# A change to a kernel

A Trainium2 kernel in raw Bass. Each change is traced through the code before it is run; then its result is given, and at the end why.

## The inputs

From the reference program:

~~~python
D_MODEL = 1024
BATCH = 1
SEQ = 1024
DEPTH = 2
GRID_W = 64
CTX_LEN = 256
N_HEADS = 8
N_KV_HEADS = 2
HEAD_DIM = 64
GROUP = N_HEADS // N_KV_HEADS
ATTN_W = N_HEADS * HEAD_DIM
KV_W = N_KV_HEADS * HEAD_DIM
SHORT_W = 512
SHORT_K = 3
CONF_W = 512
CONF_K = 31
N_BRANCH = 3
Q_BLOCK = 128
ROPE_THETA = 10000.0
RMS_EPS = 1e-6
LN_EPS = 1e-5
SPLIT_SIZES = (ATTN_W, KV_W, KV_W, ATTN_W,
               SHORT_W, SHORT_W, SHORT_W, SHORT_W,
               CONF_W, CONF_W, CONF_W,
               N_BRANCH * D_MODEL)
D_IN = sum(SPLIT_SIZES)
K_LO = ATTN_W
V_HI = ATTN_W + 2 * KV_W
kernel_name = "hybrid_gqa_shortconv_conformer_dit_block"
_drawn_inputs = setup_inputs
def setup_inputs(seed: int = 0) -> dict:
    key = jax.random.key(seed)
    ks = jax.random.split(key, 24)
    f32 = jnp.float32
    beta = (8.0 * DEPTH) ** -0.25
    def nrm(k, shape, scale):
        return jax.random.normal(k, shape, f32) * scale
    return {
        "x": nrm(ks[0], (BATCH, SEQ, D_MODEL), 1.0),
        "c": nrm(ks[1], (BATCH, D_MODEL), 1.0),
        "ctx": nrm(ks[2], (BATCH, CTX_LEN, D_MODEL), 1.0),
        "c_ctx": nrm(ks[3], (D_MODEL,), 1.0),
        "w_mod": nrm(ks[4], (DEPTH, D_MODEL, 3 * D_MODEL), D_MODEL ** -0.5),
        "b_mod": nrm(ks[5], (DEPTH, 3 * D_MODEL), 0.02),
        "w_in": nrm(ks[6], (DEPTH, D_MODEL, D_IN), D_MODEL ** -0.5),
        "q_gain": 1.0 + nrm(ks[7], (DEPTH, HEAD_DIM), 0.02),
        "k_gain": 1.0 + nrm(ks[8], (DEPTH, HEAD_DIM), 0.02),
        "w_proj_attn": nrm(ks[9], (DEPTH, ATTN_W, D_MODEL), beta * ATTN_W ** -0.5),
        "w_short_conv": nrm(ks[10], (DEPTH, SHORT_K, SHORT_W), SHORT_K ** -0.5),
        "w_proj_short": nrm(ks[11], (DEPTH, SHORT_W, D_MODEL), beta * SHORT_W ** -0.5),
        "w_conf_dw": nrm(ks[12], (DEPTH, CONF_K, CONF_W), CONF_K ** -0.5),
        "b_conf_dw": nrm(ks[13], (DEPTH, CONF_W), 0.02),
        "conf_ln_g": 1.0 + nrm(ks[14], (DEPTH, CONF_W), 0.02),
        "conf_ln_b": nrm(ks[15], (DEPTH, CONF_W), 0.02),
        "w_proj_conf": nrm(ks[16], (DEPTH, CONF_W, D_MODEL), beta * CONF_W ** -0.5),
        "b_proj_conf": nrm(ks[17], (DEPTH, D_MODEL), 0.02),
        "w_out": nrm(ks[18], (DEPTH, D_MODEL, D_MODEL), beta * D_MODEL ** -0.5),
        "post_ln_g": 1.0 + nrm(ks[19], (DEPTH, D_MODEL), 0.02),
        "post_ln_b": nrm(ks[20], (DEPTH, D_MODEL), 0.02),
    }
def setup_inputs(seed=0):
    import zlib
    import numpy as np
    out = dict(_drawn_inputs(seed))
    spreads = {}
    factors = {'ctx': 8.0,
     'c_ctx': 6.027,
     'b_mod': 6.147,
     'q_gain': 8.0,
     'k_gain': 8.0,
     'b_conf_dw': 8.0,
     'conf_ln_g': 58.661,
     'conf_ln_b': 53.441,
     'b_proj_conf': 35.364}
    for name, (base, spread) in spreads.items():
        noise = np.random.default_rng([zlib.crc32(name.encode()), seed]).standard_normal(out[name].shape)
        drawn = base * np.exp(spread * noise) if base else spread * noise
        out[name] = __import__('jax').numpy.asarray(drawn.astype(out[name].dtype))
    for name, factor in factors.items():
        out[name] = (out[name] * factor).astype(out[name].dtype)
    return out
~~~

## The kernel

This version passes the check below. Parts that the changes do not touch are left out, as marked.

~~~python
from contextlib import ExitStack
import numpy as np
import concourse.bass as bass
from concourse import mybir
F32 = mybir.dt.float32
F32R = mybir.dt.float32r
ACT = mybir.ActivationFunctionType
ALU = mybir.AluOpType
AX_X = mybir.AxisListType.X
P = 128
D = 1024
KD = D // P
LAT, CTX = 1024, 256
TALL = LAT + CTX
NTOK = TALL // P
DEPTH = 2
# ... lines 17 to 20 left out
KW = W3 // P
# ... lines 22 to 28 left out
TL = [TALL] + [LAT] * (DEPTH - 1)
# ... lines 30 to 40 left out
N_G = 24
I_QKV, I_G, I_ZA, I_CONF, I_SHORT, I_ZC, I_M, I_OUT, NJ = 0, 6, 30, 34, 42, 58, 62, 86, 102
N_PRE = 8
J0 = [0, NJ + N_PRE]
GRP = 512
# ... lines 46 to 50 left out
O_K, O_Q0, O_KT0, O_KT1, O_Q1, O_Q2, O_Q3, O_V = range(8)
QKV_OPS = (O_K, O_Q0, O_Q1, O_Q2, O_Q3, O_V)
O_CMEAN, O_CVAR, N_OPS = 8, 9, 14
O_OMEAN, O_OVAR = (10, 12), (11, 13)
SLOT = (0, 1536)
TB = (3072, 3584)
FB = (0, 512)
PT0 = (1024, 3072)
S0 = 1536
# ... lines 60 to 63 left out
def chunks(n):
    return [(c, min(512, n - c)) for c in range(0, n, 512)]
# ... lines 66 to 69 left out
def group(l, g):
    return (0, GRP) if g == 0 else (GRP, TL[l] - GRP)
# ... lines 72 to 77 left out
def pieces(l, op):
    n = sum(len(op_cols(a, b)) for a in range(DEPTH) for b in range(N_OPS) if (a, b) < (l, op))
    return [(n + i, c, m) for i, (c, m) in enumerate(op_cols(l, op))]
# ... lines 81 to 89 left out
def is_gate(n):
    return tile_of(n)[1] < 0 or I_G <= tile_of(n)[1] < I_ZA
def jobs_of(n):
# ... lines 93 to 99 stand in the diff
    l, i = tile_of(n)
    if i < 0:
        return chunk_base(l) + i + 1
    return chunk_base(l) + sum(g <= i - I_G for g, _, _ in gate_chunks(l))
def att_units(l):
    u = [(t, g, 0, NTOK) for t in range(LAT // P) for g in range(NKV)]
    if TL[l] > LAT:
        u += [(t, g, LAT // P, CTX // P) for t in range(LAT // P, NTOK) for g in range(NKV)]
    return u
def unit_base(l):
    return sum(len(att_units(a)) for a in range(l))
def step_base(l):
    return sum(u[3] for a in range(l) for u in att_units(a))
def q_at(nk):
# ... lines 114 to 127 stand in the diff
    if nk == 2:
        return (0, 1, 2, 3) if kt == 1 else ()
    return {3: (0,), 5: (1,), 7: (2,), 8: (3,)}.get(kt, ())
def pt_table():
    out, n = {}, [0, 0]
    def put(key, bank):
        out[key] = (bank, n[bank])
        n[bank] += 1
    for l in range(DEPTH):
        U = att_units(l)
        put((l, "q", 0, 0), 0)
        put((l, "q", 1, 0), 1)
        for un, kt in steps_of(l):
            nk = U[un][3]
            put((l, "T", un, kt), kt % 2)
            if un + 2 < len(U) and kt == q_at(nk):
# ... lines 144 to 163 stand in the diff
    a, b = FILL[l][key]
    return range(a // 24, b // 24)
def done_tiles(l, key):
    ch = gate_chunks(l)
    return [ch[c][0] for c in done_chunks(l, key) if c + 1 == len(ch) or ch[c + 1][0] != ch[c][0]]
# ... lines 169 to 175 left out
def build(nc, hT_in, cvec, wmod, w8, w4, vecs, gains, rope, ident_in, outT):
    with ExitStack() as ctx:
# ... lines 178 to 211 left out
        stgP = [at(f"stgP{i}", [P, GRP], F32, rY + 4 * B5 + i * 2048) for i in range(N_PRE)]
# ... lines 213 to 220 left out
        Z = [at("Z0", [P, KD, GRP], F32, rX), at("Z1", [P, KD, TALL - GRP], F32, rX + KD * GRP * 4)]
# ... lines 222 to 244 left out
        ones = small("ones", [P, P])
# ... lines 246 to 259 left out
        PS = ctx.enter_context(nc.psum_tensor("PS", [P, 4096], F32))
        hT1 = nc.dram_tensor("hT1", [KD, P, TALL], F32, kind="Internal").ap()
        yAd = nc.dram_tensor("yAd", [KW, P, TALL], F32, kind="Internal").ap()
        graw = nc.dram_tensor("graw", [N_G, P, TALL], F32, kind="Internal").ap()
        tabs = nc.dram_tensor("tabs", [4, P, TALL], F32, kind="Internal").ap()
        def tbank(f, n):
            return PS[:, TB[f % 2]:TB[f % 2] + n]
# ... lines 267 to 284 left out
        s_pst = sem("early_gate_stored")
# ... lines 286 to 289 left out
        t_done = sem("piece_done")
# ... lines 291 to 307 left out
        s_vhi = sem("v_hi")
        s_khi = sem("k_hi")
        s_kv = sem("kv_ready")
# ... lines 311 to 315 left out
        s_s = sem("scores")
        s_nm = sem("neg_max")
# ... lines 318 to 338 left out
        s_lacc = sem("ln_square_added")
        s_csum = sem("ln_sum")
        s_dev = sem("ln_deviation")
        s_lsq = sem("ln_square")
        s_std = sem("ln_std")
        s_norm = sem("ln_normalised")
# ... lines 345 to 358 left out
        def _(sp):
            def load(n):
                l, i = tile_of(n)
                w = wide(i)
# ... lines 363 to 369 stand in the diff
                    sp.wait_ge(wsplit[n % 2], n // 2 * 2)
                sp.dma_start(wraw[n % 2][:, :w], src).then_inc(wland[n % 2], 16)
# ... lines 372 to 383 left out
            for l in range(DEPTH):
                j0 = J0[l]
                T = TL[l]
                for i in range(2, I_CONF):
                    load(j0 + i)
                    if l > 0 and i == 2:
                        for t, d in enumerate((0, 1, 4, 5)):
                            sp.wait_ge(s_norm, 20 * l)
# ... lines 392 to 443 left out
                src = hT_in if l == 0 else hT1
# ... lines 445 to 460 left out
        def _(pool):
# ... lines 462 to 489 left out
            for l in range(DEPTH):
# ... lines 491 to 512 left out
                units = att_units(l)
                ub = unit_base(l)
                def dup(un):
                    t, g, _, _ = units[un]
# ... lines 517 to 524 left out
                        qo[:, t, g * 4 * HD:(g + 1) * 4 * HD].rearrange("p (h u d) -> p h u d", h=4, u=1)
                        .broadcast_to([P, 4, 2, HD])).then_inc(s_qd, 1)
                def refill(key):
# ... lines 528 to 534 stand in the diff
                for i in range(4):
                    refill(("p", i))
                dup(3)
                for un, kt in steps_of(l):
                    if kt == q_at(units[un][3]) and un + 4 < len(units):
# ... lines 540 to 562 left out
        def _(pe):
            mmul = nc.tensor.matmul
# ... lines 565 to 600 left out
            def piece_wait(f):
                if f >= 2:
                    wait_piece(pe, f - 2)
# ... lines 604 to 609 left out
            def stat(l, op, src, which=(0, 1, 2)):
                for f, c, n in [p for i, p in enumerate(pieces(l, op)) if i in which]:
                    piece_wait(f)
                    mmul(tbank(f, n), ones[:], src[:, c:c + n], start=True, stop=True).then_inc(t_done, 1)
# ... lines 614 to 636 left out
            for l in range(DEPTH):
# ... lines 638 to 640 left out
                def to_tokens(op, i):
                    n = QKV_OPS.index(op)
                    pe.wait_ge(s_fc, 6 * l + n + 1)
                    turn_piece(l, op, i, lambda t: fc[n % 2][:, t * P:(t + 1) * P])
# ... lines 645 to 679 left out
                def gate_slice(key):
                    for pos in range(*FILL[l][key]):
                        g, c, m = gate_chunks(l)[pos // 24]
                        gate_matmul(j0 + I_G + g, xb + pos // 24, pos % 24, c, m)
                units = att_units(l)
                ub, sb = unit_base(l), step_base(l)
                order = steps_of(l)
                def q_fill(un):
                    bank, n = PT[l, "q", un, 0]
                    pe.wait_ge(s_qd, ub + un + 1)
# ... lines 690 to 694 left out
                    ins.then_inc(pt_done[bank], 1)
                def scores(un, h):
                    _, g, k0, nk = units[un]
# ... lines 698 to 704 stand in the diff
                        for a, x in enumerate((qTh, qTl)):
                            ins = mmul(PS[:, s0 + c:s0 + c + m], x[un % 2][:, h * P:(h + 1) * P],
                                       kT[:, g, k0 * P + c:k0 * P + c + m], start=(a == 0), stop=(a == 1))
                    ins.then_inc(s_s, 1)
# ... lines 709 to 716 left out
                def pv(step):
                    un, kt = order[step]
                    _, g, k0, nk = units[un]
# ... lines 720 to 722 left out
                    if kt == 0 and ub + un > 0:
                        pe.wait_ge(s_o, ub + un)
                    for a, x in enumerate((PTh, PTl)):
                        ins = mmul(PS[:, O0:O0 + 512], Vt[:, k0 + kt, g, :], x[b][:],
# ... lines 727 to 729 left out
                def next_q(un, kt, nk):
                    if un + 2 < len(units) and kt == q_at(nk):
                        q_fill(un + 2)
# ... lines 733 to 742 stand in the diff
                    scores(0, h)
                    if h == 3:
                        for f, _, _ in pieces(l, O_V):
                            wait_piece(pe, f)
                        q_fill(1)
                    gate_slice(("p", h))
                pe.wait_ge(s_kv, 3 * (l + 1))
                for step, (un, kt) in enumerate(order):
                    nk = units[un][3]
                    if kt == 0:
                        pe.wait_ge(s_pn, 4 * (ub + un + 1))
# ... lines 754 to 768 left out
                pe.wait_ge(s_o, ub + len(units))
                pe.wait_ge(f_free, xb + len(gate_chunks(l)))
# ... lines 771 to 785 left out
                def mean_inside(k):
                    if k in (2, 3, 5):
                        pe.wait_ge(s_csum, 6 * l + 1)
                        stat(l, O_CMEAN, e[4], ((2, 3, 5).index(k),))
                job(j0 + I_ZC + 3, T, Uh, Ul, mean_inside)
                def var_inside(k):
                    if k >= 1:
                        pe.wait_ge(s_csum, 6 * l + 2)
                        stat(l, O_CVAR, e[5], (k - 1,))
                for q in range(N_G):
                    before = None
                    if q == 0:
                        pe.wait_ge(s_yb, KW * (l + 1))
                    if q == 2:
                        before = var_inside
                    if q == 8:
                        before = lambda k: pe.wait_ge(s_ya, KW * l + k + 1)
                    if q == 16:
                        before = lambda k: pe.wait_ge(s_yc, KW * l + k + 1)
                    job(j0 + I_M + q, T, *((YAh, YAl) if q // 8 == 1 else (Yh, Yl)), before)
                def sums_inside(mean_job, var_job, j):
                    def hook(k):
                        if (j, k) == mean_job:
                            pe.wait_ge(s_csum, 6 * l + 3)
                            stat(l, O_OMEAN[0], e[4])
                        if (j, k) == var_job:
                            pe.wait_ge(s_csum, 6 * l + 4)
                            stat(l, O_OVAR[0], e[5])
                    return hook
                nxt = l + 1 < DEPTH
                c0, w = group(l, 0)
# ... lines 817 to 819 left out
                c0, w = group(l, 1)
                for j in range(KD):
                    job(j0 + I_OUT + KD + j, w, Mh, Ml, sums_inside((0, 3), (2, 1) if nxt else (3, 1), j), c0)
# ... lines 823 to 831 stand in the diff
                    for i in range(N_PRE):
                        for r in range(24):
                            if (i, r) == (0, 12):
# ... lines 835 to 844 stand in the diff
            act.wait_ge(s_c, 48)
            act.wait_ge(s_ones, 4)
            fn(csilu[:, :, 0:2], craw[:], ACT.Silu).then_inc(s_csilu, 1)
            def u_high_float(l, j, src, dst, c0, w):
                for a, m, who in segs(TALL):
                    lo, hi = max(a, c0), min(a + m, c0 + w)
                    if lo < hi:
                        ins = fn(dst[:, lo:hi], src[:, lo - c0:hi - c0], ACT.Identity,
# ... lines 853 to 855 left out
            for j in range(KD):
# ... lines 857 to 860 left out
                fn(Uh[:, j, :], hL[j][:], ACT.Copy).then_inc(s_ufp, 1)
            for l in range(DEPTH):
# ... lines 863 to 865 left out
                def evac(n):
                    wait_job(act, j0 + n)
                    if n >= 2:
                        act.wait_ge(t_done, last_piece(l, QKV_OPS[n - 2]) + 1)
                    Tn = qkv_width(l, n)
                    fn(fc[n % 2][:, :Tn], slot(n % 2, Tn), ACT.Copy).then_inc(sfree[n % 2], 1)
                    wait_slot(act, j0 + n)
                    act.sem_inc(s_fc, 1)
                def copy_pieces(op, dst, scale=1.0):
                    for f, c, n in pieces(l, op):
                        act.wait_ge(t_done, f + 1)
                        fn(dst[:, c:c + n], tbank(f, n), ACT.Copy, scale=scale).then_inc(t_free[f % 2], 1)
                    wait_piece(act, f)
                def square(op):
# ... lines 880 to 885 left out
                    fn(sq[:, :Tn], raw[i % 2][:, :Tn], ACT.Square).then_inc(s_sq, 1)
                def k_hi(g):
# ... lines 888 to 895 stand in the diff
                def gate_out(key):
                    for chunk in done_chunks(l, key):
                        x = xb + chunk
                        y = x - N_PRE * l
                        g, c, m = gate_chunks(l)[chunk]
                        act.wait_ge(f_done, x + 1)
                        if y >= 2:
                            act.wait_ge(s_gst[x % 2], y // 2 * 16)
                        fn(stg[x % 2][:, :m], PS[:, FB[x % 2]:FB[x % 2] + m], ACT.Copy).then_inc(f_free, 1)
                        act.wait_ge(f_free, x + 1)
                        act.dma_start(graw[g][:, c:c + m], stg[x % 2][:, :m]).then_inc(s_gst[x % 2], 16)
# ... lines 907 to 918 left out
                square(O_Q2)
                square(O_Q3)
# ... lines 921 to 927 stand in the diff
                    bank, n = PT[l, "q", un, 0]
                    act.wait_ge(pt_done[bank], n + 1)
                    fn(qTh[un % 2][:], PS[:, PT0[bank]:PT0[bank] + 512], ACT.Copy,
                       scale=HD ** -0.5).then_inc(pt_hi[bank], 1)
                def exps(un, h):
# ... lines 933 to 939 stand in the diff
                    act.wait_ge(s_pv, ub + un + 1)
# ... lines 941 to 946 stand in the diff
                    exps(0, h)
                    if h == 3:
                        q_hi(1)
                    gate_out(("p", h))
                before = None
                for step, (un, kt) in enumerate(steps_of(l)):
                    nk = units[un][3]
# ... lines 954 to 966 stand in the diff
                        gate_out(before)
                    before = (un, kt)
                o_copy(len(units) - 1)
                gate_out(before)
                gate_out(("e", 0))
                gate_out(("e", 1))
                for i in range(KW):
                    wait_job(act, j0 + I_ZA + i)
                    if i >= 2:
                        act.wait_ge(s_yaf, KW * l + i - 1)
                    fn(e[4 + i % 2][:, :T], slot(i % 2, T), ACT.Silu).then_inc(sfree[i % 2], 1)
                for p in range(2):
                    act.wait_ge(s_gst[p], 8 * (xb - N_PRE * l + len(gate_chunks(l))))
# ... lines 980 to 982 left out
                for i in range(KW):
# ... lines 984 to 986 left out
                    fn(e[0][:, :T], slot(0, T), ACT.Sigmoid).then_inc(sfree[0], 1)
# ... lines 988 to 993 left out
                for i in range(KW):
# ... lines 995 to 997 left out
                    fn(e[0][:, :T], slot(0, T), ACT.Copy).then_inc(sfree[0], 1)
# ... lines 999 to 1001 left out
                    fn(e[4][:, :T], slot(0, T), ACT.Silu).then_inc(sfree[0], 1)
                    act.wait_ge(s_ybf, KW * l + i + 1)
                    fn(Yh[:, i, :T], e[3][:, :T], ACT.Copy).then_inc(s_ybh, 1)
                def silu_z(i):
# ... lines 1006 to 1008 left out
                    fn(hc[:, i, :T], slot(i % 2, T), ACT.Silu).then_inc(sfree[i % 2], 1)
                def squares(first, srcs):
                    for n, s in enumerate(srcs):
                        act.wait_ge(s_dev, first + n + 1)
                        if n >= 2:
                            act.wait_ge(s_lacc, first + n - 1)
                        fn(e[n % 2][:, :T], s, ACT.Square).then_inc(s_lsq, 1)
                def mean(op, nt):
                    copy_pieces(op, e[4], float(KD) / nt)
                    act.sem_inc(s_mean, 1)
                def root(op, nt):
                    for f, c, n in pieces(l, op):
                        act.wait_ge(t_done, f + 1)
# ... lines 1022 to 1024 left out
                    act.sem_inc(s_std, 1)
# ... lines 1026 to 1031 left out
                def attn_hi(i):
                    act.wait_ge(s_yal[i % 2], 16 * (2 * l + i // 2 + 1))
                    fn(YAh[:, i, :T], e[i % 2][:, :T], ACT.Copy).then_inc(s_yah, 1)
                def conf_act(i):
                    act.wait_ge(s_norm, 20 * l + i + 1)
                    fn(cv[:, i, :T], cv[:, i, :T], ACT.Silu, scale=vec[:, l, V_CG + i:V_CG + i + 1],
                       bias=vec[:, l, V_CB + i:V_CB + i + 1]).then_inc(s_hact, 1)
                def conf_hi(i):
                    wait_job(act, j0 + I_M + 7)
                    act.wait_ge(s_ycf, KW * l + i + 1)
                    fn(Yh[:, i, :T], cv[:, i, :T], ACT.Copy).then_inc(s_ych, 1)
                def merged_hi(j):
                    act.wait_ge(s_mgf, KD * l + j + 1)
                    fn(Mh[:, j, :T], e[4 + j % 2][:, :T], ACT.Copy).then_inc(s_mgh, 1)
                wait_job(act, j0 + I_ZC + 3)
                for q in range(N_G):
                    act.wait_ge(s_gl[q % 2], 16 * (N_G // 2 * l + q // 2 + 1))
                    fn(e[2 + q % 2][:, :T], e[2 + q % 2][:, :T], ACT.Sigmoid).then_inc(s_sg, 1)
                    if q == 2:
                        root(O_CVAR, KW)
                    if q == 3:
                        attn_hi(0)
# ... lines 1054 to 1063 stand in the diff
                nxt = l + 1 < DEPTH
                if l == 0:
                    act.wait_ge(s_mod, 5)
                def scaled(g, j):
                    n = j0 + I_OUT + g * KD + j
                    c0, w = group(l, g)
                    wait_job(act, n)
                    if j >= 2:
                        act.wait_ge(s_z, KD * (2 * l + g) + j - 1)
                    for a, m, who in segs(T):
                        lo, hi = max(a, c0), min(a + m, c0 + w)
                        if lo < hi:
                            ins = fn(e[j % 2][:, lo:hi], PS[:, SLOT[n % 2] + lo - c0:SLOT[n % 2] + hi - c0], ACT.Copy,
                                     scale=mod[:, l, 2 * KD + j, who:who + 1])
                    ins.then_inc(sfree[n % 2], 1)
                def group_squares(g, js):
                    c0, w = group(l, g)
                    first = 20 * l + KW + KD * g
                    for j in js:
                        act.wait_ge(s_dev, first + j + 1)
                        if j >= 2:
                            act.wait_ge(s_lacc, first + j - 1)
                        fn(e[j % 2][:, c0:c0 + w], Z[g][:, j, :w], ACT.Square).then_inc(s_lsq, 1)
                def new_h(g, js):
                    c0, w = group(l, g)
                    done = KD * (2 * l + g)
                    for j in js:
                        act.wait_ge(s_norm, 20 * l + KW + KD * g + j + 1)
                        fn(Z[g][:, j, :w], Z[g][:, j, :w], ACT.Identity, scale=vec[:, l, V_PG + j:V_PG + j + 1],
                           bias=vec[:, l, V_PB + j:V_PB + j + 1]).then_inc(s_hn, 1)
                    for j in js:
                        act.wait_ge(s_hn, done + j + 1)
                        if nxt:
                            act.dma_start(hT1[j][:, c0:c0 + w], Z[g][:, j, :w]).then_inc(s_hst, 16)
                        else:
                            act.dma_start(outT[j][:, c0:c0 + w], Z[g][:, j, :w]).then_inc(s_outst, 16)
                def next_u(g, p):
# ... lines 1101 to 1104 left out
                    u_high_float(l + 1, 2 * p, Z[g][:, 2 * p, :], e[2], c0, w)
                    for j in (2 * p, 2 * p + 1):
                        act.wait_ge(s_um[j % 2], KD // 2 * (1 + g) + p + 1)
                        fn(Uh[:, j, c0:c0 + w], e[2 + j % 2][:, c0:c0 + w], ACT.Copy).then_inc(s_ufp, 1)
                def early_gate(i):
                    x = chunk_base(l + 1) - N_PRE + i
# ... lines 1111 to 1117 stand in the diff
                group_squares(0, range(4))
                scaled(1, 0)
                group_squares(0, range(4, KD))
                scaled(1, 1)
                if nxt:
                    root(O_OVAR[0], KD)
                    scaled(1, 2)
# ... lines 1125 to 1147 left out
                    next_u(1, 3)
                    act.wait_ge(s_pst, 16 * N_PRE)
                else:
# ... lines 1151 to 1163 stand in the diff
        @block.vector
        def _(dve):
            st = Steps(dve, c_dve)
            tt, stt, ts = nc.vector.tensor_tensor, nc.vector.scalar_tensor_tensor, nc.vector.tensor_scalar
# ... lines 1168 to 1173 left out
            def mod_col(turn):
                l, part = ((0, 2), (1, 0), (1, 1), (1, 2))[turn]
                dve.wait_ge(s_modtr, turn + 2)
                cols = PS[:, TB[0]:TB[0] + 512].rearrange("p (m a q w) -> p a q m w", m=4, a=2, q=2, w=32)
# ... lines 1178 to 1187 left out
            cols = PS[:, TB[0]:TB[0] + 512].rearrange("p (m q w) -> p q m w", m=4, q=4, w=32)
# ... lines 1189 to 1199 left out
            for j in range(KD):
# ... lines 1201 to 1204 left out
                tt(Ul[:, j, :], hL[j][:], Uh[:, j, :].bitcast(F32), ALU.subtract).then_inc(s_u, 1)
            for l in range(DEPTH):
# ... lines 1207 to 1237 left out
                def q_out(i):
                    def f(Tn):
                        tt(qo[:, :Tn // P, i * P:(i + 1) * P], qa[:, :Tn].rearrange("p (t c) -> p t c", c=P),
                           qb[:, :Tn].rearrange("p (t c) -> p t c", c=P), ALU.add).then_inc(s_q, 1)
                    return f
                def k_lo(g):
                    for i, (f, c, n) in enumerate(pieces(l, O_KT0 + g)):
                        dve.wait_ge(s_khi, 6 * l + 3 * g + i + 1)
                        tt(kT[HD:P, g, c:c + n], tbank(f, n)[HD:P], kT[HD:P, g, c:c + n].bitcast(F32),
# ... lines 1247 to 1261 stand in the diff
                k_lo(0)
                k_lo(1)
# ... lines 1264 to 1267 left out
                normed(2, T, e[4], e[5], q_out(1))
                mean_square(3, T)
# ... lines 1270 to 1276 stand in the diff
                    bank, n = PT[l, "q", un, 0]
                    dve.wait_ge(pt_hi[bank], n + 1)
                    stt(qTl[un % 2][:], PS[:, PT0[bank]:PT0[bank] + 512], HD ** -0.5, qTh[un % 2][:].bitcast(F32),
                        ALU.mult, ALU.subtract).then_inc(pt_free[bank], 1)
                def maxes(un, h):
# ... lines 1282 to 1288 stand in the diff
                    p, r = Pr[:, un % 2, h, :nk * P], ri[:, un % 2, h:h + 1]
                    dve.wait_ge(s_exp, x + 1)
# ... lines 1291 to 1294 left out
                def o_out(un):
                    t, g, _, _ = units[un]
                    dve.wait_ge(s_oc, ub + un + 1)
                    dst = qo[:, t, g * 4 * HD:(g + 1) * 4 * HD].rearrange("p (a q) -> p a q", q=P)
                    hi, lo = (x.rearrange("p (a b q) -> p a b q", a=2, b=2)
                              for x in (PS[0:HD, O0:O0 + 512], ob[HD:P]))
                    for b in range(2):
# ... lines 1302 to 1307 stand in the diff
                        norm(0, h - 1)
                q_lo(1)
                norm(0, 3)
                for step, (un, kt) in enumerate(steps_of(l)):
                    nk = units[un][3]
# ... lines 1313 to 1315 left out
                    tt(PTl[b][:], PS[:, PT0[bank]:PT0[bank] + 512], PTh[b][:].bitcast(F32),
                       ALU.subtract).then_inc(pt_free[bank], 1)
                    if un > 0 and kt == 1:
                        o_out(un - 1)
# ... lines 1320 to 1330 stand in the diff
                    if i >= 2:
                        dve.wait_ge(s_yast[i % 2], 16 * (2 * l + 1))
                    wait_slot(dve, j0 + I_ZA + i)
                    tt(e[2 + i % 2][:, :T].rearrange("p (t c) -> p t c", c=P), qo[:, :T // P, i * P:(i + 1) * P],
                       e[4 + i % 2][:, :T].rearrange("p (t c) -> p t c", c=P), ALU.mult).then_inc(s_yaf, 1)
                tap_at = [0]
                def conv_taps(count):
                    for s in range(tap_at[0], tap_at[0] + count):
# ... lines 1339 to 1344 left out
                        if s % len(TAPS) == len(TAPS) - 1:
                            dve.sem_inc(s_conv, 1)
# ... lines 1347 to 1349 left out
                dve.wait_ge(s_pad, sum(len(segs(t)) + 1 for t in TL[:l + 1]))
                for i in range(KW):
# ... lines 1352 to 1358 left out
                    dve.sem_inc(sfree[1], 1)
# ... lines 1360 to 1373 left out
                for i in range(KW):
# ... lines 1375 to 1399 left out
                    tt(Yl[:, i, :T], e[3][:, :T], Yh[:, i, :T].bitcast(F32), ALU.subtract).then_inc(s_yb, 1)
# ... lines 1401 to 1403 left out
                def add_square(j, first, c0, w):
                    dve.wait_ge(s_lsq, first + j + 1)
                    total, x = e[5][:, c0:c0 + w], e[j % 2][:, c0:c0 + w]
                    if j == 0:
                        nc.vector.tensor_copy(total, x).then_inc(s_lacc, 1)
                    else:
                        dve.wait_ge(s_lacc, first + j)
                        tt(total, total, x, ALU.add).then_inc(s_lacc, 1)
# ... lines 1412 to 1414 left out
                dve.sem_inc(s_csum, 1)
                dve.wait_ge(s_mean, 3 * l + 1)
                for i in range(KW):
                    tt(cv[:, i, :T], cv[:, i, :T], e[4][:, :T], ALU.subtract).then_inc(s_dev, 1)
# ... lines 1419 to 1421 left out
                dve.wait_ge(s_lacc, 20 * l + KW)
                dve.sem_inc(s_csum, 1)
                def conf_norm(i):
                    tt(cv[:, i, :T], cv[:, i, :T], e[4][:, :T], ALU.mult).then_inc(s_norm, 1)
                def conf_out(i):
                    dve.wait_ge(s_hact, KW * l + i + 1)
                    wait_slot(dve, j0 + I_ZC + i)
                    tt(cv[:, i, :T], cv[:, i, :T], hc[:, i, :T], ALU.mult).then_inc(s_ycf, 1)
                def attn_lo(i):
                    dve.wait_ge(s_yah, KW * l + i + 1)
                    tt(YAl[:, i, :T], e[i % 2][:, :T], YAh[:, i, :T].bitcast(F32), ALU.subtract).then_inc(s_ya, 1)
                def conf_lo(i):
                    dve.wait_ge(s_ych, KW * l + i + 1)
                    tt(Yl[:, i, :T], cv[:, i, :T], Yh[:, i, :T].bitcast(F32), ALU.subtract).then_inc(s_yc, 1)
                def merged_lo(j):
                    dve.wait_ge(s_mgh, KD * l + j + 1)
                    tt(Ml[:, j, :T], e[4 + j % 2][:, :T], Mh[:, j, :T].bitcast(F32), ALU.subtract).then_inc(s_mg, 1)
                for q in range(N_G):
                    branch, j = divmod(q, KD)
# ... lines 1441 to 1446 stand in the diff
                    elif branch == 1:
                        tt(tmp, y, gate, ALU.mult).then_inc(sfree[n % 2], 1)
                    else:
# ... lines 1450 to 1453 left out
                    dve.sem_inc(s_gp, 1)
                    if branch == 1:
                        st.done(tt(ACC[:, j, :T], ACC[:, j, :T], tmp, ALU.add))
                    elif branch == 2:
# ... lines 1458 to 1471 stand in the diff
                nxt = l + 1 < DEPTH
                def z_sum(g, j):
                    c0, w = group(l, g)
                    done = KD * (2 * l + g)
                    wait_slot(dve, j0 + I_OUT + g * KD + j)
                    dve.wait_ge(s_hin[j], 16 * (2 * l + g + 2))
                    stt(Z[g][:, j, :w], e[2 + j % 2][:, c0:c0 + w], ALPHA, e[j % 2][:, c0:c0 + w], ALU.mult,
                        ALU.add).then_inc(s_z, 1)
                    dve.wait_ge(s_z, done + j + 1)
                    total = e[4][:, c0:c0 + w]
                    if j == 1:
                        st.done(tt(total, Z[g][:, 0, :w], Z[g][:, 1, :w], ALU.add))
                    elif j > 1:
                        st.done(tt(total, total, Z[g][:, j, :w], ALU.add))
                    if j == KD - 1:
                        dve.sem_inc(s_csum, 1)
                def deviations(g, js):
                    c0, w = group(l, g)
                    first = 20 * l + KW + KD * g
                    for j in js:
                        tt(Z[g][:, j, :w], Z[g][:, j, :w], e[4][:, c0:c0 + w], ALU.subtract).then_inc(s_dev, 1)
                        if j >= 1:
                            add_square(j - 1, first, c0, w)
                    if j == KD - 1:
                        add_square(j, first, c0, w)
                        dve.wait_ge(s_lacc, first + KD)
                        dve.sem_inc(s_csum, 1)
                def normalised(g, js):
                    c0, w = group(l, g)
                    for j in js:
                        tt(Z[g][:, j, :w], Z[g][:, j, :w], e[4][:, c0:c0 + w], ALU.mult).then_inc(s_norm, 1)
                def next_u(g, p):
# ... lines 1504 to 1508 left out
                    for j in (2 * p, 2 * p + 1):
                        dve.wait_ge(s_ufp, KD * (1 + g) + j + 1)
                        tt(Ul[:, j, c0:c0 + w], e[2 + j % 2][:, c0:c0 + w], Uh[:, j, c0:c0 + w].bitcast(F32),
                           ALU.subtract).then_inc(s_u, 1)
# ... lines 1513 to 1519 left out
                if nxt:
# ... lines 1521 to 1525 left out
                    normalised(0, range(4, KD))
                    z_sum(1, 3)
                    next_u(0, 2)
                    next_u(0, 3)
                    for j in range(4, KD):
                        z_sum(1, j)
# ... lines 1532 to 1542 stand in the diff
                    for p in range(4):
                        if p < 3:
                            normalised(1, (2 * p + 2, 2 * p + 3))
                        next_u(1, p)
                else:
                    normalised(1, range(KD))
# ... lines 1549 to 1565 left out
def kernel(**inputs):
# ... lines 1567 to 1569 left out
    w8, w4, vecs, gains = [], [], [], []
# ... lines 1571 to 1604 left out
~~~

## The check

Each version is built for the chip and then run in the instruction-level simulator with its race detector on. The run must end, and the outputs must be finite and agree with the reference within bounds. A version can fail by a data race, a semaphore race, a deadlock, NaN or inf, wrong values, a read of memory that it has not written, or a refusal by the build. The simulator fills memory that was never written with NaN and refuses most reads of bytes that still belong to an earlier tile.

## Change 1, to the kernel above

~~~diff
--- before.py
+++ after.py
@@ -93,7 +93,7 @@
     l, i = tile_of(n)
     return l * ((NJ - N_G) // 2) + (i - (N_G if i >= I_ZA else 0)) // 2 + 1
 def gate_chunks(l):
-    return [(g, c, m) for g in range(N_G) for c, m in chunks(TL[l]) if l == 0 or g >= N_PRE or c >= GRP]
+    return [(g, c, m) for g in range(N_G) for c, m in chunks(TL[l]) if l == 0 or g < N_G - N_PRE or c >= GRP]
 def chunk_base(l):
     return sum(len(gate_chunks(a)) for a in range(l)) + (N_PRE if l > 0 else 0)
 def chunks_until(n):
@@ -114,14 +114,16 @@
     return 5 if nk > 2 else 1
 def heads_at(nk, kt):
     if nk == 2:
-        return (0, 1, 2) if kt == 0 else (3,)
+        return (0, 1, 2, 3) if kt == 0 else ()
     return (kt // 2,) if kt % 2 == 0 and kt < 8 else ()
 def exps_at(nk, kt):
     if nk == 2:
-        return (0, 1, 2) if kt == 0 else (3,)
+        return (0, 1, 2, 3) if kt == 0 else ()
     return (kt // 2,) if kt % 2 == 1 and kt < 8 else ()
 def score_at(h, nk):
-    return S0 + (512 * (h % 3) if nk == 2 else 0)
+    return S0 + (256 * h if nk == 2 else 0)
+def with_bank(h, nk):
+    return h | 1 if nk == 2 else h
 def steps_of(l):
     return [(un, kt) for un, u in enumerate(att_units(l)) for kt in range(u[3])]
 def norms_at(nk, kt):
@@ -144,20 +146,23 @@
                 put((l, "q", un + 2, 0), 0 if nk > 2 else 1)
     return out
 PT = pt_table()
-SLICE_LAT = {0: (4, 8, 4, 6, 4, 6, 4, 8, 8, 8), 1: (2, 6, 2, 5, 2, 5, 2, 6, 6, 6)}
-SLICE_CTX = (10, 20)
+SLICE_LAT = {0: (4, 9, 4, 7, 4, 7, 4, 9, 9, 9), 1: (2, 7, 2, 6, 2, 5, 2, 6, 6, 6)}
+SLICE_CTX = (12, 22)
 def fill_table(l):
-    points = [(("a", i), 36) for i in range(3)] + [(("p", i), 24) for i in range(4)]
+    points = [(("a", i), n) for i, n in enumerate((32, 32, 12, 20))] + [(("p", i), 24) for i in range(4)]
     for un, kt in steps_of(l):
         points.append(((un, kt), SLICE_LAT[l][kt] if att_units(l)[un][3] > 2 else SLICE_CTX[kt]))
     points.append((("e", 0), 24))
-    total = 24 * len(gate_chunks(l))
-    out, at = {}, 0
+    cols = [m for _, _, m in gate_chunks(l) for _ in range(24)]
+    out, at, used, want = {}, 0, 0, 0
     for key, n in points:
-        out[key] = (at, at + n)
-        at += n
-    assert at < total, (at, total)
-    out["e", 1] = (at, total)
+        want += 512 * n
+        first = at
+        while used + cols[at] <= want:
+            used += cols[at]
+            at += 1
+        out[key] = (first, at)
+    out["e", 1] = (at, len(cols))
     return out
 FILL = [fill_table(l) for l in range(DEPTH)]
 def done_chunks(l, key):
@@ -363,7 +368,7 @@
                 if w == W3:
                     src = w4[l, i - I_M]
                 elif i < 0:
-                    src = w8[l, I_G + N_PRE + i]
+                    src = w8[l, I_G + N_G + i]
                 else:
                     src = w8[l, i if i < I_M else N_WIN + (i - I_OUT) % KD]
                 if n >= 2:
@@ -528,7 +533,7 @@
                     for g in done_tiles(l, key):
                         split(j0 + I_G + g + 2)
                 dup(0)
-                for i in range(3):
+                for i in range(4):
                     refill(("a", i))
                 dup(1)
                 dup(2)
@@ -698,7 +703,7 @@
                     bank, n = PT[l, "q", un, 0]
                     pe.wait_ge(pt_free[bank], n + 1)
                     s0 = score_at(h, nk)
-                    before = 4 * (ub + un) + (max(h - 2, 0) if nk == 2 else h)
+                    before = 4 * (ub + un) + (0 if nk == 2 else h)
                     if before > 0:
                         pe.wait_ge(s_exp, before)
                     for c, m in chunks(nk * P):
@@ -733,10 +738,12 @@
                 wait_slot(pe, j0 + 4)
                 gate_slice(("a", 0))
                 gate_slice(("a", 1))
-                for i in range(3):
-                    to_tokens(O_V, i)
+                to_tokens(O_V, 0)
+                to_tokens(O_V, 1)
                 q_fill(0)
                 gate_slice(("a", 2))
+                to_tokens(O_V, 2)
+                gate_slice(("a", 3))
                 wait_slot(pe, j0 + 5)
                 pe.wait_ge(s_kv, 3 * l + 2)
                 for h in range(4):
@@ -823,9 +830,6 @@
                 def last_mean():
                     pe.wait_ge(s_csum, 6 * l + 5)
                     stat(l, O_OMEAN[1], e[4])
-                def last_var():
-                    pe.wait_ge(s_csum, 6 * l + 6)
-                    stat(l, O_OVAR[1], e[5])
                 if nxt:
                     wait_slot(pe, j0 + NJ - 2)
                     pe.wait_ge(s_u, 2 * KD)
@@ -835,10 +839,18 @@
                                 last_mean()
                             gate_matmul(J0[l + 1] - N_PRE + i, chunk_base(l + 1) - N_PRE + i, r, 0, GRP)
                         if i == 3:
-                            last_var()
+                            pe.wait_ge(s_csum, 6 * l + 6)
+                            stat(l, O_OVAR[1], e[5])
                 else:
                     last_mean()
-                    last_var()
+                    (f, c, n), = pieces(l, O_OVAR[1])
+                    piece_wait(f)
+                    for j in range(KD):
+                        pe.wait_ge(s_lsq, 20 * l + KW + KD + j + 1)
+                        ins = mmul(tbank(f, n), ones[:], e[j % 4][:, c:c + n], start=(j == 0), stop=(j == KD - 1))
+                        if j < KD - 4:
+                            ins.then_inc(s_lacc, 1)
+                    ins.then_inc(t_done, 1)
         @block.scalar
         def _(act):
             fn = nc.scalar.activation
@@ -888,8 +900,8 @@
                     for f, c, n in pieces(l, O_KT0 + g):
                         act.wait_ge(t_done, f + 1)
                         fn(kT[:, g, c:c + n], tbank(f, n), ACT.Copy).then_inc(s_khi, 1)
-                def v_hi():
-                    for f, c, n in pieces(l, O_V):
+                def v_hi(which):
+                    for f, c, n in [pieces(l, O_V)[i] for i in which]:
                         act.wait_ge(t_done, f + 1)
                         fn(Vt[:, c // P:(c + n) // P, :, 0:HD],
                            tbank(f, n).rearrange("p (t g d) -> p t g d", g=NKV, d=HD), ACT.Copy).then_inc(s_vhi, 1)
@@ -921,7 +933,7 @@
                 evac(5)
                 gate_out(("a", 0))
                 gate_out(("a", 1))
-                v_hi()
+                v_hi((0, 1))
                 units = att_units(l)
                 ub, sb = unit_base(l), step_base(l)
                 def q_hi(un):
@@ -933,7 +945,7 @@
                     g, nk = un % 2, units[un][3]
                     s0 = score_at(h, nk)
                     m = 4 * g + h
-                    act.wait_ge(s_nm, 4 * (ub + un) + h + 1)
+                    act.wait_ge(s_nm, 4 * (ub + un) + with_bank(h, nk) + 1)
                     fn(Pr[:, g, h, :nk * P], PS[:, s0:s0 + nk * P], ACT.Exp, bias=nm[:, m:m + 1],
                        accum_out=rs[:, g, h:h + 1]).then_inc(s_exp, 1)
                 def o_copy(un):
@@ -941,6 +953,8 @@
                     fn(ob[HD:P], PS[HD:P, O0:O0 + 512], ACT.Copy).then_inc(s_oc, 1)
                 q_hi(0)
                 gate_out(("a", 2))
+                v_hi((2,))
+                gate_out(("a", 3))
                 act.wait_ge(s_q, 4 * (l + 1))
                 act.wait_ge(s_kv, 3 * (l + 1))
                 for h in range(4):
@@ -954,13 +968,13 @@
                     bank, n = PT[l, "T", un, kt]
                     act.wait_ge(pt_done[bank], n + 1)
                     fn(PTh[(sb + step) % 3][:], PS[:, PT0[bank]:PT0[bank] + 512], ACT.Copy).then_inc(pt_hi[bank], 1)
-                    if un > 0 and kt == 1:
-                        o_copy(un - 1)
                     if nk > 2 and un + 2 < len(units) and kt == q_at(nk):
                         q_hi(un + 2)
                     if un + 1 < len(units):
                         for h in exps_at(nk, kt):
                             exps(un + 1, h)
+                    if un > 0 and kt == 1:
+                        o_copy(un - 1)
                     if nk == 2 and un + 2 < len(units) and kt == q_at(nk):
                         q_hi(un + 2)
                     if before is not None:
@@ -1054,10 +1068,10 @@
                         attn_hi(1)
                     if q in (6, 7):
                         attn_hi(q - 4)
-                    if 4 <= q < 8:
-                        conf_act(q - 4)
-                    if 11 <= q < 15:
-                        conf_hi(q - 11)
+                    if 5 <= q < 9:
+                        conf_act(q - 5)
+                    if 12 <= q < 16:
+                        conf_hi(q - 12)
                     if q > 16:
                         merged_hi(q - 17)
                 merged_hi(KD - 1)
@@ -1111,7 +1125,7 @@
                     act.wait_ge(f_done, x + 1)
                     fn(stgP[i][:], PS[:, FB[x % 2]:FB[x % 2] + GRP], ACT.Copy).then_inc(f_free, 1)
                     act.wait_ge(f_free, x + 1)
-                    act.dma_start(graw[i][:, :GRP], stgP[i][:]).then_inc(s_pst, 16)
+                    act.dma_start(graw[N_G - N_PRE + i][:, :GRP], stgP[i][:]).then_inc(s_pst, 16)
                 for j in range(KD):
                     scaled(0, j)
                 mean(O_OMEAN[0], KD)
@@ -1151,13 +1165,20 @@
                     scaled(1, 2)
                     root(O_OVAR[0], KD)
                     scaled(1, 3)
+                    scaled(1, 4)
                     new_h(0, range(4))
-                    scaled(1, 4)
+                    scaled(1, 5)
                     new_h(0, range(4, KD))
-                    for j in range(5, KD):
+                    for j in range(6, KD):
                         scaled(1, j)
                     mean(O_OMEAN[1], KD)
-                    group_squares(1, range(KD))
+                    c0, w = group(l, 1)
+                    first = 20 * l + KW + KD
+                    for j in range(KD):
+                        act.wait_ge(s_dev, first + j + 1)
+                        if j >= 4:
+                            act.wait_ge(s_lacc, first + j - 3)
+                        fn(e[j % 4][:, c0:c0 + w], Z[1][:, j, :w], ACT.Square).then_inc(s_lsq, 1)
                     root(O_OVAR[1], KD)
                     new_h(1, range(0, 4))
                     new_h(1, range(4, KD))
@@ -1247,15 +1268,15 @@
                            ALU.subtract).then_inc(t_free[f % 2], 1)
                     wait_piece(dve, f)
                     dve.sem_inc(s_kv, 1)
-                def v_lo():
-                    for i, (f, c, n) in enumerate(pieces(l, O_V)):
+                def v_lo(which):
+                    for i in which:
+                        f, c, n = pieces(l, O_V)[i]
                         dve.wait_ge(s_vhi, 3 * l + i + 1)
                         tt(Vt[:, c // P:(c + n) // P, :, HD:P].rearrange("p t g d -> p (t g) d"),
                            tbank(f, n).rearrange("p (h d) -> p h d", d=HD),
                            Vt[:, c // P:(c + n) // P, :, 0:HD].rearrange("p t g d -> p (t g) d").bitcast(F32),
                            ALU.subtract).then_inc(t_free[f % 2], 1)
                     wait_piece(dve, f)
-                    dve.sem_inc(s_kv, 1)
                 mean_square(0, TALL)
                 normed(0, TALL, e[0], e[1], k_out)
                 mean_square(1, T)
@@ -1270,7 +1291,7 @@
                 mean_square(4, T)
                 normed(3, T, e[4], e[5], q_out(2))
                 normed(4, T, e[4], e[5], q_out(3))
-                v_lo()
+                v_lo((0, 1))
                 units = att_units(l)
                 ub, sb = unit_base(l), step_base(l)
                 def q_lo(un):
@@ -1282,7 +1303,7 @@
                     g, nk = un % 2, units[un][3]
                     s0 = score_at(h, nk)
                     m = 4 * g + h
-                    dve.wait_ge(s_s, 4 * (ub + un) + h + 1)
+                    dve.wait_ge(s_s, 4 * (ub + un) + with_bank(h, nk) + 1)
                     nc.vector.reduce_max(nm[:, m:m + 1], PS[:, s0:s0 + nk * P], AX_X, negate=True).then_inc(s_nm, 1)
                 def norm(un, h):
                     x, nk = 4 * (ub + un) + h, units[un][3]
@@ -1302,6 +1323,8 @@
                         ins = tt(dst[b * HD:(b + 1) * HD], hi[:, :, b], lo[:, :, b], ALU.add)
                     ins.then_inc(s_o, 1)
                 q_lo(0)
+                v_lo((2,))
+                dve.sem_inc(s_kv, 1)
                 for h in range(4):
                     maxes(0, h)
                     if h > 0:
@@ -1320,11 +1343,13 @@
                     if un + 1 < len(units):
                         for h in heads_at(nk, kt):
                             maxes(un + 1, h)
-                    if un + 2 < len(units) and kt == q_at(nk):
+                    if nk > 2 and un + 2 < len(units) and kt == q_at(nk):
                         q_lo(un + 2)
                     if un + 1 < len(units):
                         for h in norms_at(nk, kt):
                             norm(un + 1, h)
+                    if nk == 2 and un + 2 < len(units) and kt == q_at(nk):
+                        q_lo(un + 2)
                 o_out(len(units) - 1)
                 dve.wait_ge(s_o, ub + len(units))
                 for i in range(KW):
@@ -1441,6 +1466,8 @@
                     n = j0 + I_M + q
                     wait_job(dve, n)
                     dve.wait_ge(s_sg, N_G * l + q + 1)
+                    if q == KD:
+                        dve.wait_ge(s_norm, 20 * l + KW)
                     y, gate, tmp = slot(n % 2, T), e[2 + q % 2][:, :T], e[4 + q % 2][:, :T]
                     if branch == 0:
                         tt(ACC[:, j, :T], y, gate, ALU.mult).then_inc(sfree[n % 2], 1)
@@ -1458,14 +1485,17 @@
                         tt(tmp, ACC[:, j, :T], tmp, ALU.add).then_inc(s_mgf, 1)
                     if q == 2:
                         inverse_std(3 * l, 0, T)
-                    if 3 <= q < 7:
-                        conf_norm(q - 3)
+                    if q == 3:
+                        attn_lo(0)
+                        attn_lo(1)
+                    if q in (6, 7):
+                        attn_lo(q - 4)
                     if 4 <= q < 8:
-                        attn_lo(q - 4)
-                    if 7 <= q < 11:
-                        conf_out(q - 7)
-                    if 11 <= q < 15:
-                        conf_lo(q - 11)
+                        conf_norm(q - 4)
+                    if 8 <= q < 12:
+                        conf_out(q - 8)
+                    if 12 <= q < 16:
+                        conf_lo(q - 12)
                     if q > 16:
                         merged_lo(q - 17)
                 merged_lo(KD - 1)
@@ -1532,11 +1562,20 @@
                 else:
                     z_sum(1, 2)
                     inverse_std(3 * l + 1, *group(l, 0))
-                    normalised(0, range(KD))
-                    for j in range(3, KD):
+                    z_sum(1, 3)
+                    normalised(0, range(4))
+                    z_sum(1, 4)
+                    normalised(0, range(4, KD))
+                    for j in range(5, KD):
                         z_sum(1, j)
                 dve.wait_ge(s_mean, 3 * l + 3)
-                deviations(1, range(KD))
+                if nxt:
+                    deviations(1, range(KD))
+                else:
+                    c0, w = group(l, 1)
+                    for j in range(KD):
+                        tt(Z[1][:, j, :w], Z[1][:, j, :w], e[4][:, c0:c0 + w], ALU.subtract).then_inc(s_dev, 1)
+                    dve.wait_ge(s_dev, 20 * l + KW + 2 * KD)
                 inverse_std(3 * l + 2, *group(l, 1))
                 if nxt:
                     normalised(1, range(2))
~~~

### Trace

1. The hunks in order.
 - `gate_chunks`: layer 1 now omits the first 512 columns of gates 16..23, formerly 0..7.
 - `heads_at`, `exps_at`, `score_at`, `with_bank`: context units (nk = 2) take four heads at kt 0. Scores sit at 1536 + 256h, two heads per PSUM bank.
 - `SLICE_*`, `fill_table`: slices counted in columns, four "a" points.
 - SP `load`, ACT `early_gate`: `w8` index and `graw` index follow the new gates.
 - Pool: `refill` over four "a" keys.
 - PE: `scores` waits on `s_exp` differently; V piece 2 moves after slice a2; the last variance is accumulated straight from `e[j % 4]`.
 - ACT: `v_hi(which)`, the `s_nm` threshold in `exps`, `o_copy` after the exps, conf steps one later, last-layer squares over four buffers.
 - DVE: `v_lo(which)`, the `s_s` threshold in `maxes`, `q_lo` order, an `s_norm` wait at q == 8, attn/conf order, last-layer deviations.

2. Gate chunks. Layer 0 has 24 × 3 = 72. Layer 1 has 16 × 2 + 8 = 40. `chunk_base(1)` = 72 + 8 = 80. Early tile i = -8 loads `w8[1, I_G + 16]`, and `early_gate(0)` stores `graw[16]`; i = -1 gives gate 23. The names match the omitted set. The final `s_gst` wait in layer 1 is 8 × (80 - 8 + 40) = 896, which is 56 stores of 16 per parity, and y runs 72..111. Consistent.

3. Does `cols[at]` run off the end? Layer 0 totals 24 × 24 × 1280 columns, 1440 units of 512. The points total 96 + 96 + 16 × 66 + 4 × 34 + 24 = 1408. Layer 1: 960 against 96 + 96 + 16 × 44 + 24 = 920. Both stay short, so `out["e", 1]` takes the rest.

4. V pieces. PE order is a0, a1, V0, V1, q0, a2, V2, a3. ACT order is a0, a1, `v_hi((0, 1))`, `q_hi(0)`, a2, `v_hi((2,))`, a3. DVE order is `v_lo((0, 1))`, `q_lo(0)`, `v_lo((2,))`, `dve.sem_inc(s_kv, 1)`. V2 needs the bank of V0, which `v_lo((0, 1))` frees first. The final `wait_piece` on V2 covers V0, of the same parity, and the earlier call covers V1. `s_kv` still rises by three per layer. The order agrees on all three engines. Pool completes its four "a" refills from work that PE performs before `q_fill(1)`, so `dup(1)` is not starved by them.

5. Context scores inside one bank. Heads 0 and 1 occupy 1536..2047, heads 2 and 3 occupy 2048..2559. The Trainium skill's PSUM page says two engines must not touch one bank and quadrant together, reads included. With `with_bank`, `maxes(un, 0)` waits for head 1's scores, and `exps(un, 0)` waits for head 1's maximum. A new unit's scores wait for every exp of the unit before. The start flag of head 1 clears bits and not data, and head 0's group is complete by then. For bank safety the waits hold.

6. Do those stronger waits still match the issue order? The schedule lists use the nk of the current unit, while `exps` and `maxes` look up the nk of their own unit. The two differ at the last latent unit of layer 0. `att_units(0)` gives 8 × 2 = 16 latent units (0..15, nk = 10) and then 16..19 with nk = 2, since `TL[0]` = 1280 > 1024.

7. Unit 15, by hand, ub = 0. `heads_at(10, kt)` gives head 0 at kt 0, head 1 at kt 2, head 2 at kt 4, head 3 at kt 6. `exps_at(10, kt)` gives head 0 at kt 1, head 1 at kt 3. DVE program around it:
 - step (15, 0): PTl subtraction, then `maxes(16, 0)`, whose wait is `s_s` >= 64 + (0 | 1) + 1 = 66;
 - step (15, 1): PTl subtraction, `o_out(14)`;
 - step (15, 2): PTl subtraction, then `maxes(16, 1)`.
 Earlier units contribute 64 to `s_nm`. `maxes(16, 0)` makes it 65 and `maxes(16, 1)` makes it 66.

8. ACT at step (15, 1): it copies PTh for that step, then `for h in exps_at(nk, kt): exps(un + 1, h)` calls `exps(16, 0)`. There nk = `units[16][3]` = 2, and `with_bank(0, 2)` is 1, so the line `act.wait_ge(s_nm, 4 * (ub + un) + with_bank(h, nk) + 1)` waits for 64 + 1 + 1 = 66. Only `maxes(16, 1)` supplies the 66th increment.

9. Can DVE reach `maxes(16, 1)` while ACT is blocked? In its step (15, 2) DVE must first issue `tt(PTl[b][:], PS[:, PT0[bank]:PT0[bank] + 512], PTh[b][:].bitcast(F32), ...)`. The PTh operand is made by ACT's `fn(PTh[(sb + step) % 3][:], ...)` of step (15, 2), which increments `pt_hi[bank]`. That instruction stands after the blocked `exps(16, 0)` in ACT's program. The three lines above the DVE subtraction, with its own wait, are left out. The data dependency nevertheless requires this step's PTh, and the analogous `q_lo` shows `dve.wait_ge(pt_hi[bank], n + 1)`. Both queues are strict FIFO by the Trainium skill's TensorE page, so neither engine passes its blocked instruction.

10. Cycle: ACT `exps(16, 0)` waits for DVE `maxes(16, 1)`; that stands behind DVE's PTl of (15, 2); that needs ACT's PTh of (15, 2), which stands behind `exps(16, 0)`. No other printed line increments `s_nm`. The former threshold was 65, met at step (15, 0), so the old transition ran. Whether DVE stops even earlier, in `maxes(16, 0)`, depends on PE's order in lines that are left out; that would be the same class.

11. Context to context, un = 16 to 17: at kt 0 all four heads are scored, maximised and exponentiated together, so the thresholds are met there. Unit 0 has nk = 10 and is unaffected. Layer 1 has no context units. The fault lies solely at the 15 to 16 transition.

12. The last-layer variance. ACT squares into `e[j % 4]` and from j = 4 waits for `s_lacc` of j - 3, raised by PE after reading square j - 4. PE increments `s_lacc` for j < 4 only, four in all, and j = 7 needs the fourth. The index agrees. `e[4]` holds the mean and is outside the four buffers. The accumulation starts at j = 0 and stops at j = 7 in one bank. DVE no longer calls `add_square` there, so its increments do not mix with PE's. No hang is visible.

13. The later gate loop. `attn_lo(0)` and `attn_lo(1)` stand after q 3, where ACT issues `attn_hi(0)`; `attn_hi(2)` and `attn_hi(3)` stand at q 6 and 7 on both sides. `conf_norm` runs at q 4..7 and `conf_act` at 5..8. `conf_out` runs at 8..11 and waits on `s_hact`. `conf_hi` and `conf_lo` run at 12..15. Nothing here is met before the attention stop.

14. Weighing: the cycle in steps 8 to 10 is fixed by program order and counts, independent of timing, and occurs in layer 0 before any output. Everything examined ahead of it closes. The forecast is a deadlock with ACT waiting for `s_nm` = 66 at the transition from unit 15 to unit 16.

Verdict before the run: it deadlocks (chance of passing: 4 in 100).

### Result

The version deadlocked.

~~~text
DeadlockException: Deadlock detected!
simulate(): machine quiescent with 54 timeline(s) still parked — deadlock:
  core 0 I-1135: parked on SemWait { wait: SyncWait { sync_type: semaphore, id: 126, ant_name: Some("gate_chunk_done"), wait_mode: sem_ge_imm, wait_value: Some(60), wait_reg: None }, receive_overhead_ns: 35 }
  core 0 I-18718: parked on SemWait { wait: SyncWait { sync_type: semaphore, id: 175, ant_name: Some("neg_max"), wait_mode: sem_ge_imm, wait_value: Some(66), wait_reg: None }, receive_overhead_ns: 8 }
  core 0 I-21427: parked on SemWait { wait: SyncWait { sync_type: semaphore, id: 179, ant_name: Some("o_low_copied"), wait_mode: sem_ge_imm, wait_value: Some(15), wait_reg: None }, receive_overhead_ns: 7 }
[cut]
~~~

## Trying a fix

Steps 8 to 10 found it: `neg_max` 66 is ACT's `exps(16, 0)`. `o_low_copied` 15 is DVE's `o_out(14)`, one step earlier than traced, because `o_copy(14)` now follows that exp. The paired thresholds stay; maxima and exps must be issued in pairs too. The message is cut.

~~~diff
--- before.py
+++ after.py
@@ -972,5 +972,5 @@
                         q_hi(un + 2)
                     if un + 1 < len(units):
-                        for h in exps_at(nk, kt):
+                        for h in (exps_at(nk, kt) if units[un + 1][3] == nk else {3: (0, 1), 7: (2, 3)}.get(kt, ())):
                             exps(un + 1, h)
                     if un > 0 and kt == 1:
@@ -1342,5 +1342,5 @@
                         o_out(un - 1)
                     if un + 1 < len(units):
-                        for h in heads_at(nk, kt):
+                        for h in (heads_at(nk, kt) if units[un + 1][3] == nk else {2: (0, 1), 6: (2, 3)}.get(kt, ())):
                             maxes(un + 1, h)
                     if nk > 2 and un + 2 < len(units) and kt == q_at(nk):
~~~

In unit 15, DVE takes maxima in pairs at kt 2 and 6, and ACT takes exps at kt 3 and 7. `o_copy(14)` is no longer blocked. Deferring the maxima also keeps `maxes(16, 2)` from standing before `q_lo(17)`. Norms at kt 3, 5, 7 and 8 still find their exps. PE likely issues scores at kt 0, 2, 4 and 6. The remaining risk is a later fault in layer 1 that the stop hid. Chance of passing: 77 in 100.

The patched version deadlocked.

~~~text
DeadlockException: Deadlock detected!
simulate(): machine quiescent with 51 timeline(s) still parked — deadlock:
  core 0 I-1153: parked on SemWait { wait: SyncWait { sync_type: semaphore, id: 126, ant_name: Some("gate_chunk_done"), wait_mode: sem_ge_imm, wait_value: Some(66), wait_reg: None }, receive_overhead_ns: 35 }
  core 0 I-1155: parked on DeviceAcquire { device: Engine { engine: Pool, component: WAIT_STAGE }, role: OTHER, parts: DeviceParts { mask: 65535, mode: 0 } }
  core 0 I-1156: parked on DeviceAcquire { device: Engine { engine: Pool, component: WAIT_STAGE }, role: OTHER, parts: DeviceParts { mask: 65535, mode: 0 } }
  core 0 I-1158: parked on DeviceAcquire { device: Engine { engine: Pool, component: WAIT_STAGE }, role: OTHER, parts: DeviceParts { mask: 65535, mode: 0 } }
[cut]
~~~

### A second try, on top of the first

The first fault is gone: Pool's `gate_chunk_done` wait rose from 60 to 66, beyond unit 15. Another fault now shows; the cut message names no ACT or PE wait. In units of 24 rows by 512 columns, `SLICE_CTX = (12, 22)` ends (17, 0) at 1294 and (17, 1) at 1316. Chunk 63 ends at 1284, chunk 65 starts at 1308 in the same bank. PE, likely waiting on `f_free` in slice (17, 1), needs `gate_out((17, 0))`, which ACT places behind `o_copy(16)` and `q_hi(19)`. The PE work of `q_hi(19)` likely follows that slice. In (19, 1), chunk 69 even needs chunk 67 of its own slice. Context slices must keep such starts out of kt 1; (10, 20) does. `gate_out(before)` must then precede the last `o_copy`, for chunk 69.

~~~diff
--- before.py
+++ after.py
@@ -148,5 +148,5 @@
 PT = pt_table()
 SLICE_LAT = {0: (4, 9, 4, 7, 4, 7, 4, 9, 9, 9), 1: (2, 7, 2, 6, 2, 5, 2, 6, 6, 6)}
-SLICE_CTX = (12, 22)
+SLICE_CTX = (10, 20)
 def fill_table(l):
     points = [(("a", i), n) for i, n in enumerate((32, 32, 12, 20))] + [(("p", i), 24) for i in range(4)]
@@ -981,6 +981,6 @@
                         gate_out(before)
                     before = (un, kt)
+                gate_out(before)
                 o_copy(len(units) - 1)
-                gate_out(before)
                 gate_out(("e", 0))
                 gate_out(("e", 1))
~~~

Slices now end at 1258, 1278, 1288, 1308, 1318, 1338, 1348 and 1368. Chunk 65 starts in (18, 0), after ACT freed chunk 63 in (17, 1); chunk 66 starts in (18, 1), after chunk 64 was freed in (18, 0). No chunk starts in (17, 1) or (19, 1). Chunk 69 starts in ("e", 0), and chunk 67 is freed before the last `o_copy`. Layer 0 ends at 1392 of 1440. PE's left-out order and untested later layers remain the risk. Chance of passing: 70 in 100.

The patched version passed the check.

The pass confirms the four edits together, none alone; the patched version was not run on a chip. They cure both hangs and give up 16 units of context slices to the closing ones. All three uses of "must" overstate. Single-head waits in unit 16, with scoring held per head, and an earlier `gate_out` in the context steps are alternatives to the first two. The move of the last `gate_out` was likely not needed with (10, 20): in the kernel before change 1, chunk 54 starts at 1296 in ("e", 0), and chunk 52, which ends at 1272 in (19, 1), is copied out behind the last `o_copy`; that kernel passed. The fault that the first stop hid lay in layer 0, whose chunks number 72, and not in layer 1. Try 2 guesses PE's left-out order. ACT's context `gate_out` still follows `q_hi`, so larger slices could hang again.

## Why change 1 failed

A wait may count only increments whose program does not depend on what stands behind the wait. Change 1 made unit 16 wait by pair while unit 15 still issued its heads singly. Before it, each head's threshold counted no later head.

The second hang has a like rule. A gate chunk cannot enter a bank before ACT has copied out the chunk two before it, so that copy may not stand behind work that PE issues after the entry. Before the change the table counted 24 positions for each chunk; counted in columns, a 256-column chunk takes 12 units, which puts the end of chunk 67 and the start of chunk 69 in one slice. From the end of chunk 63 to the start of chunk 65 it is still 24 units; there the slice ends at 1294 and 1316 put that start in the slice right after that end. That PE's slice precedes this work is likely, as its lines are left out.

The waits of the first hang are compiled into the program, and the ACT and DVE queues are FIFO by the Trainium skill, so a chip would hang there too (not run).

The trace in hindsight. The forecast was right. Steps 7, 8 and 10 decided it.

Step 9 is true of step (15, 2), where the PTl subtraction precedes `maxes(16, 1)`, but it misses where DVE really stopped. Step 7 listed `o_out(14)` without testing its wait. Step 9 also rested on left-out wait lines. Step 10's doubt about `maxes(16, 0)` is settled: the parked `o_low_copied` wait puts DVE past it.

Step 11's "solely" holds for the paired thresholds but not for the change as a whole: with the transition mended, the next run still deadlocked, later in layer 0. Step 3 checked the totals of the fill table, but not which slices the chunks end and start in. The patched version changes those slices and the last `gate_out` together, so the pass does not show which of the two was needed.

To carry over. When a wait threshold is raised from one item to a pair, check at each change of unit type that the schedule of the unit doing the issuing produces both items without anything that stands behind the wait, and walk every wait between them on the other engine, including work moved behind the new wait. When slices are resized, recount where each buffer is freed and entered again, not only the total.
